# A change to a kernel

A Trainium2 kernel in raw Bass. Each change is traced through the code before it is run; then its result is given, and at the end why.

## The inputs

From the reference program:

~~~python
D_MODEL = 1024
BATCH = 1
SEQ = 512
DEPTH = 1
HEAD_DIM = 64
A_Q_HEADS = 6
A_KV_HEADS = 2
A_GROUPS = A_Q_HEADS // A_KV_HEADS
B_Q_HEADS = 6
B_KV_HEADS = 2
B_GROUPS = B_Q_HEADS // B_KV_HEADS
M_HEADS = 4
N_MEM = 256
GRID_W = 64
Q_BLOCK = 128
WINDOW = 128
ROPE_THETA = 10000.0
N_BRANCHES = 3
N_EXPERTS = 32
TOP_K = 4
D_EXPERT = D_MODEL
SWIGLU_ALPHA = 1.702
SWIGLU_LIMIT = 7.0
MOE_BLOCK = 128
EPS = 1e-6
A_Q = A_Q_HEADS * HEAD_DIM
A_KV = A_KV_HEADS * HEAD_DIM
B_Q = B_Q_HEADS * HEAD_DIM
B_KV = B_KV_HEADS * HEAD_DIM
M_Q = M_HEADS * HEAD_DIM
GATE_W = N_BRANCHES * D_MODEL
IN_WIDTH = A_Q + 2 * A_KV + B_Q + 2 * B_KV + M_Q + GATE_W
kernel_name = "hybrid_gated_gqa_window_memory_moe_encoder"
_drawn_inputs = setup_inputs
def setup_inputs(seed: int = 0) -> dict:
    key = jax.random.key(seed)
    ks = jax.random.split(key, 24)
    f32 = jnp.float32
    w = lambda k, shape, fan_in: jax.random.normal(k, shape, f32) * fan_in ** -0.5
    gain = lambda k, shape: 1.0 + 0.02 * jax.random.normal(k, shape, f32)
    small = lambda k, shape, sc: sc * jax.random.normal(k, shape, f32)
    L = DEPTH
    return {
        "x": jax.random.normal(ks[0], (BATCH, SEQ, D_MODEL), f32),
        "mem": jax.random.normal(ks[1], (BATCH, N_MEM, D_MODEL), f32),
        "norm_mix": gain(ks[2], (L, D_MODEL)),
        "w_in": w(ks[3], (L, D_MODEL, IN_WIDTH), D_MODEL),
        "q_norm_a": gain(ks[4], (L, HEAD_DIM)),
        "k_norm_a": gain(ks[5], (L, HEAD_DIM)),
        "sink_b": small(ks[6], (L, B_Q_HEADS), 0.5),
        "norm_mem": gain(ks[7], (L, D_MODEL)),
        "w_mem_kv": w(ks[8], (L, D_MODEL, 2 * M_Q), D_MODEL),
        "w_branch_a": w(ks[9], (L, A_Q, D_MODEL), A_Q),
        "w_branch_b": w(ks[10], (L, B_Q, D_MODEL), B_Q),
        "w_branch_m": w(ks[11], (L, M_Q, D_MODEL), M_Q),
        "w_out": w(ks[12], (L, D_MODEL, D_MODEL), D_MODEL),
        "norm_ffn": gain(ks[13], (L, D_MODEL)),
        "w_router": w(ks[14], (L, D_MODEL, N_EXPERTS), D_MODEL),
        "b_router": small(ks[15], (L, N_EXPERTS), 0.01),
        "w_gate_up": w(ks[16], (L, N_EXPERTS, D_MODEL, 2 * D_EXPERT), D_MODEL),
        "b_gate_up": small(ks[17], (L, N_EXPERTS, 2 * D_EXPERT), 0.02),
        "w_down": w(ks[18], (L, N_EXPERTS, D_EXPERT, D_MODEL), D_EXPERT),
        "b_down": small(ks[19], (L, N_EXPERTS, D_MODEL), 0.02),
        "norm_final": gain(ks[20], (D_MODEL,)),
    }
def setup_inputs(seed=0):
    import zlib
    import numpy as np
    out = dict(_drawn_inputs(seed))
    spreads = {}
    factors = {'norm_mix': 3.018,
     'q_norm_a': 6.422,
     'k_norm_a': 7.023,
     'sink_b': 61.576,
     'norm_mem': 5.471,
     'b_gate_up': 18.361,
     'b_down': 21.312,
     'norm_final': 8.678,
     'norm_ffn': 4.428,
     'b_router': 6.634}
    for name, (base, spread) in spreads.items():
        noise = np.random.default_rng([zlib.crc32(name.encode()), seed]).standard_normal(out[name].shape)
        drawn = base * np.exp(spread * noise) if base else spread * noise
        out[name] = __import__('jax').numpy.asarray(drawn.astype(out[name].dtype))
    for name, factor in factors.items():
        out[name] = (out[name] * factor).astype(out[name].dtype)
    return out
~~~

## The kernel

This version passes the check below. Parts that the changes do not touch are left out, as marked.

~~~python
from contextlib import ExitStack
import numpy as np
import concourse.bass as bass
from concourse import mybir
ALU = mybir.AluOpType
ACT = mybir.ActivationFunctionType
AX_X = mybir.AxisListType.X
F32 = mybir.dt.float32
F32R = mybir.dt.float32r
BF16 = mybir.dt.bfloat16
I32 = mybir.dt.int32
U32 = mybir.dt.uint32
P = 128
D = 1024
SEQ = 512
TB = SEQ // P
KD = D // P
N_MEM = 256
MB = N_MEM // P
HD = 64
N_Q = 6
GROUPS = 3
M_HEADS = 4
GRID_W = 64
EPS = 1e-6
SCALE = HD ** -0.5
MASKED = -1e30
N_EXP = 32
TOP_K = 4
ALPHA = 1.702
LIMIT = 7.0
SLOTS = 96
MAX_JOBS = (SEQ * TOP_K + N_EXP * (SLOTS - 1)) // SLOTS + 1
MOST_BLOCKS = -(-SEQ // SLOTS)
MIN_PAIRS = SEQ * TOP_K // SLOTS // 2
NJ = MAX_JOBS + MAX_JOBS % 2 + 1
QA, KA, VA = 0, 384, 512
QB, KB, VB = 640, 1024, 1152
QM, GATES = 1280, 1536
COLS = 512
UNIT = KD * COLS
W_ROPE = 4 * TB * HD
def constants():
    pos = np.arange(SEQ, dtype=np.int32)
    def cos_sin(p, d):
        inv = np.float32(10000.0) ** (-np.arange(0, d, 2, dtype=np.float32) / np.float32(d))
        ang = p.astype(np.float32)[:, None] * inv[None, :].astype(np.float32)
        c, s = np.cos(ang), np.sin(ang)
        return np.concatenate([c, c], 1), np.concatenate([-s, s], 1)
# ... lines 50 to 56 left out
    for t in range(TB):
        cols[:, t] = t * P + p
    cols[:, 4] = SEQ + p
    cols[:, 5] = -(SEQ + p)
    cols[:, 6] = p
    cols[:, 7] = 1.0
    before = (p[:, None] < p[None, :]).astype(np.float32)
# ... lines 64 to 69 left out
    def __init__(self, eng, sem, start=0):
        self.eng, self.sem, self.n = eng, sem, start
    def inc(self, ins):
        ins.then_inc(self.sem, 1)
        self.n += 1
    def link(self, ins):
        self.inc(ins)
        self.eng.wait_ge(self.sem, self.n)
def encoder_kernel(nc, x, mem, norm_mix, w_in, q_norm_a, k_norm_a, sink_b, norm_mem, w_mem_kv,
# ... lines 79 to 81 left out
    with ctx:
        KIB = 1024
        base = -(-nc.sbuf_base // 32) * 32
        ctx.enter_context(nc.sbuf_tensor("whole_sbuf", [P, (nc.sbuf_usable_end - base - 64) // 4], F32))
        def sb(name, shape, dt, at):
            return nc.alloc_sbuf_tensor_at(name, shape, dt, offset=base + at)
        def sem(name):
            return ctx.enter_context(nc.semaphore(name))
# ... lines 90 to 98 left out
        probs = sb("probs", [P, TB, COLS], F32, 120 * KIB)
        y_hi = sb("y_hi", [P, KD, SEQ], F32R, 96 * KIB)
        y_lo = sb("y_lo", [P, KD, SEQ], F32R, 112 * KIB)
        h_hi = sb("h_hi", [P, KD, SEQ], F32R, 128 * KIB)
        h_lo = sb("h_lo", [P, KD, SEQ], F32R, 144 * KIB)
        mem_hi = sb("mem_hi", [P, KD, N_MEM], F32R, 160 * KIB)
        mem_lo = sb("mem_lo", [P, KD, N_MEM], F32R, 168 * KIB)
        y_t = sb("y_t", [P, KD, SEQ], F32, 160 * KIB)
        kv_mem = sb("kv_mem", [P, MB, COLS], F32, 166 * KIB)
        merged = sb("merged", [P, TB, D], F32, 160 * KIB)
        h2 = sb("h2", [P, TB, D], F32, 160 * KIB)
        bias_f = sb("bias_f", [96, 3 * D], F32, 176 * KIB)
        q_t = sb("q_t", [P, N_Q, SEQ], F32, 176 * KIB)
        k_t = sb("k_t", [P, SEQ], F32, 188 * KIB)
        probs_t = sb("probs_t", [P, TB, SEQ], F32, 190 * KIB)
        rope_sb = sb("rope_sb", [P, 2, TB, HD], F32, 190 * KIB)
        rope_cos = sb("rope_cos", [P, 512], F32, 194 * KIB)
# ... lines 116 to 125 left out
        def small(name, shape, dt):
            nonlocal at
            t = sb(name, shape, dt, at)
            size = int(np.prod(shape[1:])) * (2 if dt == BF16 else 4)
            at += -(-size // 32) * 32
            return t
# ... lines 132 to 159 left out
        before = small("before", [P, P], F32)
# ... lines 161 to 181 left out
        zeros_e = small("zeros_e", [P, N_EXP], F32)
        assert at <= 128 * KIB
        place_t = sb("place_t", [N_EXP, TB, P], F32, 128 * KIB)
        gate_t = sb("gate_t", [N_EXP, TB, P], F32, 130 * KIB)
        logits_t = sb("logits_t", [N_EXP, TB, P], F32, 132 * KIB)
        xt_hi = sb("xt_hi", [P, KD, SLOTS], F32R, 160 * KIB)
        xt_lo = sb("xt_lo", [P, KD, SLOTS], F32R, 164 * KIB)
        xg = [sb(f"xg{i}", [SLOTS, D], F32, (168 + 4 * i) * KIB) for i in range(2)]
        at_hi = sb("at_hi", [P, KD, SLOTS], F32R, 176 * KIB)
        at_lo = sb("at_lo", [P, KD, SLOTS], F32R, 180 * KIB)
        g_sb = sb("g_sb", [SLOTS, COLS], F32, 184 * KIB)
        sg_sb = sb("sg_sb", [SLOTS, COLS], F32, 186 * KIB)
        act_sb = sb("act_sb", [SLOTS, COLS], F32, 188 * KIB)
        y_sb = sb("y_sb", [SLOTS, D], F32, 190 * KIB)
        slot_hot = sb("slot_hot", [P, TB, SLOTS], F32, 194 * KIB)
        at = 196 * KIB
        place_job = small("place_job", [P, TB, NJ], F32)
        gate_job = small("gate_job", [P, TB, NJ], F32)
        job_hot_b = small("job_hot_b", [96, NJ], BF16)
        expert_b = small("expert_b", [96, 2, SLOTS], BF16)
        slot_rhs = small("slot_rhs", [P, TB, 4], F32)
        slot_miss = small("slot_miss", [SLOTS, 2], F32)
        slot_row = small("slot_row", [SLOTS, 2], I32)
        no_row = small("no_row", [SLOTS, 1], I32)
        sum_row = small("sum_row", [SLOTS, 2], I32)
        slot_gate = small("slot_gate", [SLOTS, 2], F32)
        job_table = small("job_table", [1, 2, 64], I32)
        table_end = small("table_end", [1, 1], F32)
        mark_sb = small("mark_sb", [1, 1], F32)
        assert at <= 200 * KIB
        xf = sb("xf", [P, TB, D], F32, 96 * KIB)
        final_gain = sb("final_gain", [P, D], F32, 112 * KIB)
        final_stat = sb("final_stat", [P, 4, TB], F32, 206 * KIB + 1824)
        f_ss, f_ms, f_rt, f_rstd = (final_stat[:, n, :] for n in range(4))
        ps = ctx.enter_context(nc.psum_tensor("ps", [P, 8, 512], F32))
        h2_rows = nc.dram_tensor("h2_rows", (SEQ + SLOTS, D), F32).ap()
        x_rows = nc.dram_tensor("x_rows", (SEQ + SLOTS, D), F32).ap()
        x_in = [sem(f"x_in{t}") for t in range(TB)]
        mem_in = sem("mem_in")
        const_in = sem("const_in")
        gains_in = sem("gains_in")
        ident_in = sem("ident_in")
        rope_in = sem("rope_in")
        rope_b_in = sem("rope_b_in")
        band_in = sem("band_in")
        bias_in = sem("bias_in")
        raw_in = [sem(f"raw_in{i}") for i in range(2)]
        first_in = sem("first_in")
        part_in = [sem(f"part_in{i}") for i in range(8)]
        x2_in = sem("x2_in")
        router_in = sem("router_in")
        ones_ready = sem("ones_ready")
        pool_chain = sem("pool_chain")
        dve_chain = sem("dve_chain")
        sq_done = sem("sq_done")
        ms_ready = sem("ms_ready")
        rt_ready = sem("rt_ready")
        tr_ps_gain = sem("tr_ps_gain")
        gains_ready = sem("gains_ready")
        rstd_ready = sem("rstd_ready")
        tr_ps = sem("tr_ps")
        h_hi_done = sem("h_hi_done")
        h_lo_done = sem("h_lo_done")
        wh_done = sem("wh_done")
        wl_done = sem("wl_done")
        gemm_ps = sem("gemm_ps")
        proj_done = sem("proj_done")
        rope_done = sem("rope_done")
        band_ready = sem("band_ready")
        q_zero = sem("q_zero")
        qk_ps = sem("qk_ps")
        qk_low = sem("qk_low")
        qk_high = sem("qk_high")
        score_ps = sem("score_ps")
        max_ready = sem("max_ready")
        exp_done = sem("exp_done")
        sink_done = sem("sink_done")
        probs_ready = sem("probs_ready")
        pt_ps = sem("pt_ps")
        pt_done = sem("pt_done")
        y_ps = sem("y_ps")
        y_done = sem("y_done")
        y_hi_done = sem("y_hi_done")
        y_lo_done = sem("y_lo_done")
        gate_done = sem("gate_done")
        gated_done = sem("gated_done")
        merge_done = sem("merge_done")
        mt_ps = sem("mt_ps")
        m_hi_done = sem("m_hi_done")
        m_lo_done = sem("m_lo_done")
        x2_done = sem("x2_done")
        sq2_done = sem("sq2_done")
        ms2_ready = sem("ms2_ready")
        rt2_ready = sem("rt2_ready")
        h2_done = sem("h2_done")
        h2t_ps = sem("h2t_ps")
        h2t_a = sem("h2t_a")
        h2t_d = sem("h2t_d")
        lt_ps = sem("lt_ps")
        lt_sb = sem("lt_sb")
        lg_ps = sem("lg_ps")
        rows_out = sem("rows_out")
        top_ready = sem("top_ready")
        top_exp = sem("top_exp")
        chosen_ready = sem("chosen_ready")
        place_ps = sem("place_ps")
        blocks_ready = sem("blocks_ready")
        blocks_ps = sem("blocks_ps")
        hot_ready = sem("hot_ready")
        hot_ps = sem("hot_ps")
        place_ready = sem("place_ready")
        placet_ps = sem("placet_ps")
        placet_ready = sem("placet_ready")
        jobs_ps = sem("jobs_ps")
        table_ready = sem("table_ready")
        slot_hot_ready = sem("slot_hot_ready")
        slot_ps = sem("slot_ps")
        slot_ready = sem("slot_ready")
        moe_chain = sem("moe_chain")
        xg_in = [sem(f"xg_in{i}") for i in range(2)]
        xt_ps = sem("xt_ps")
        xt_hi_done = sem("xt_hi_done")
        xt_lo_done = sem("xt_lo_done")
        g_ready = sem("g_ready")
        sg_ready = sem("sg_ready")
        act_clamped = sem("act_clamped")
        act_ready = sem("act_ready")
        at_ps = sem("at_ps")
        at_hi_done = sem("at_hi_done")
        at_lo_done = sem("at_lo_done")
        y_ready = sem("y_ready")
        added = sem("added")
        marked = sem("marked")
        rows_kept = sem("rows_kept")
        xf_in = [sem(f"xf_in{t}") for t in range(TB)]
        fgain_in = sem("fgain_in")
        fsq_done = sem("fsq_done")
        fms_ready = sem("fms_ready")
        frt_ready = sem("frt_ready")
        out_ready = sem("out_ready")
        out_done = sem("out_done")
        w_in_k = w_in[0].rearrange("(k p) n -> p k n", p=P)
        w_kv_k = w_mem_kv[0].rearrange("(k p) n -> p k n", p=P)
        w_out_k = w_out[0].rearrange("(k p) n -> p k n", p=P)
        def kview(t, k, n):
            return t[:, 0:k * n].rearrange("p (k n) -> p k n", k=k)
        def unit_parts(u):
            r = kview(raw[u % 2], KD, COLS)
            if u < 3:
                return [(r, w_in_k[:, :, u * COLS:(u + 1) * COLS])]
            if u == 3:
                return [(r, w_kv_k)]
            if u >= 16:
                return [(r, w_out_k[:, :, (u - 16) * COLS:(u - 15) * COLS])]
            half, branch = (u - 4) // 2 // 3, (u - 4) // 2 % 3
            if u % 2 == 0:
                c = GATES + branch * D + half * COLS
                return [(r, w_in_k[:, :, c:c + COLS])]
            n = slice(half * COLS, (half + 1) * COLS)
            if branch == 2:
                return [(r[:, 0:2, :], w_branch_m[0].rearrange("(k p) n -> p k n", p=P)[:, :, n])]
            w = (w_branch_a, w_branch_b)[branch][0].rearrange("(g j d) n -> g d j n", g=2, d=HD)
            return [(r[HD * g:HD * (g + 1), 0:GROUPS, :], w[g][:, :, n]) for g in range(2)]
        UNITS = 18
        BANK = [0 if u == 3 else 4 * (u % 2) for u in range(18)]
        UNIT_K = [KD] * 4 + [KD, 3, KD, 3, KD, 2] * 2 + [KD, KD]
        UNIT_TB = [TB, TB, TB, MB] + [TB] * 14
        GEMMS = [0]
        for n in UNIT_TB:
            GEMMS.append(GEMMS[-1] + n)
        RAW_BASE, loads = [], [0, 0]
        for u in range(UNITS):
            loads[u % 2] += 16 * len(unit_parts(u))
            RAW_BASE.append(loads[u % 2])
        def halves(u):
            mid = (UNIT_K[u] + 1) // 2
            return ((0, mid), (mid, UNIT_K[u]))
        def split_high(act, u):
            if u >= 2:
                act.wait_ge(gemm_ps, GEMMS[u - 1])
            for a, b in halves(u):
                act.wait_ge(*((first_in, 16) if u == a == 0 else (raw_in[u % 2], RAW_BASE[u])))
                nc.scalar.activation(wh[u % 2][:, a * COLS:b * COLS], raw[u % 2][:, a * COLS:b * COLS],
                                     ACT.Copy).then_inc(wh_done, 1)
        def split_low(dve, u, parts=(0, 1)):
            for n in parts:
                a, b = halves(u)[n]
                dve.wait_ge(wh_done, 2 * u + n + 1)
                nc.vector.tensor_tensor(wl[u % 2][:, a * COLS:b * COLS], raw[u % 2][:, a * COLS:b * COLS],
                                        wh[u % 2][:, a * COLS:b * COLS].bitcast(F32), ALU.subtract).then_inc(wl_done, 1)
        HEADS = [("a", GROUPS * g + j, g, j) for g in range(2) for j in range(GROUPS)]
        HEADS += [("m", m // 2 + GROUPS * (m % 2), m % 2, 6 + m // 2) for m in range(M_HEADS)]
        HEADS += [("b", GROUPS * g + j, g, GROUPS + j) for g in range(2) for j in range(GROUPS)]
        NH = len(HEADS)
        FIRST = {n: "amb".index(HEADS[n][0]) for n in range(NH) if n == 0 or HEADS[n][0] != HEADS[n - 1][0]}
        FIRST_B = M_HEADS + N_Q
        WIDTH = {"m": N_MEM, "a": SEQ, "b": 3 * P}
        PAIRS = (GROUPS, M_HEADS // 2, GROUPS)
        PREP_BANKS = [0, 4, 7, 11]
        PREP_LOW = [0, 4, 7, 11]
        PREP_HIGH = [0, 3, 5, 8]
        def window(qb):
            lo, hi = max(qb - 1, 0), min(qb + 2, TB)
            return lo, hi, lo - (qb - 1)
        wgu = w_gate_up[0].rearrange("e (k p) n -> e p k n", p=P)
        wdn = w_down[0].rearrange("e (k p) n -> e p k n", p=P)
        PARTS, HALF = 12, UNIT // 2
        RAW_SLOTS, SPLIT_SLOTS = 8, 6
        LEAD = 4
        def expert_part(e, p):
            c, f = p // 2, p % 2
            if c < 4:
                n = (c % 2) * D + (c // 2) * COLS
                return wgu[e, :, 4 * f:4 * f + 4, n:n + COLS]
            k = 4 * (c - 4) + 2 * f
            return wdn[e, :, k:k + 2, :]
        def half_of(ring, m, slots):
            m = m % slots
            return ring[m // 2][:, (m % 2) * HALF:(m % 2 + 1) * HALF]
        def raw_part(m):
            t = half_of(raw, m, RAW_SLOTS)
            return t.rearrange("p (k n) -> p k n", n=COLS if m % PARTS < 8 else D)
        W1, G1 = 2 * UNITS, GEMMS[UNITS]
        def wait_low(eng, i, m):
            eng.wait_ge(wl_done, i * (2 * PARTS) + (W1 + m + 1))
        def wait_raw(eng, i, m):
            eng.wait_ge(part_in[m % RAW_SLOTS], i * 48 + 16 * (m // RAW_SLOTS + 1))
        CHAIN, FIRST_CHAIN = 3, 1
        block = ctx.enter_context(nc.Block())
        @block.sync
        def _(sp):
            sp.dma_start(ident[:], fixed[:, 0:P]).then_inc(ident_in, 16)
            for t in range(TB):
                sp.dma_start(x_sb[:, t, :], x[0, t * P:(t + 1) * P, :]).then_inc(x_in[t], 16)
            def load_unit(u):
                if u >= 2:
                    sp.wait_ge(wl_done, 2 * (u - 1))
                for dst, src in unit_parts(u):
                    sp.dma_start(dst, src).then_inc(raw_in[u % 2], 16)
            mid = KD // 2
            sp.dma_start(kview(raw[0], KD, COLS)[:, 0:mid, :], w_in_k[:, 0:mid, 0:COLS]).then_inc(first_in, 16)
# ... lines 423 to 448 left out
            for m in range(4):
                sp.wait_ge(wl_done, 2 * (UNITS - 1 + m // 2))
                sp.dma_start(raw_part(m), expert_part(0, m)).then_inc(part_in[m], 16)
            sp.dma_start(h2_rows[SEQ:SEQ + SLOTS, :], x[0, 0:SLOTS, :]).then_inc(rows_out, 16)
            sp.wait_ge(wl_done, 2 * UNITS + 1)
            sp.dma_start(raw_part(8), expert_part(0, 8)).then_inc(part_in[0], 16)
# ... lines 455 to 459 left out
            def load_part(e, i, m):
                if m >= RAW_SLOTS:
                    wait_low(sp, i, m - RAW_SLOTS)
                sp.dma_start(raw_part(m), expert_part(e, m % PARTS)).then_inc(part_in[m % RAW_SLOTS], 16)
            sp.wait_ge(table_ready, 1)
            for m in range(9, RAW_SLOTS + LEAD):
                load_part(0, 0, m)
            sp.wait_ge(xg_in[0], 16)
            for m in (6, 7):
                load_part(0, 0, m)
# ... lines 470 to 473 left out
            with sp.Fori(0, pairs_but_one) as i:
                for b in range(2):
                    e = sp.value_load(job_table[0:1, 0, bass.ds(i * 2 + b + 2, 1)], min_val=0, max_val=N_EXP - 1)
                    for p in range(PARTS):
                        load_part(e, i, 2 * PARTS + b * PARTS + p)
# ... lines 479 to 490 left out
        def _(act):
# ... lines 492 to 510 left out
            def take_mem():
                for q in range(KD // 2):
                    act.wait_ge(tr_ps, KD + q + 1)
                    for k in (2 * q, 2 * q + 1):
                        ins = nc.scalar.activation(mem_hi[:, k, :], ps[:, 4 + q, (k % 2) * N_MEM:(k % 2 + 1) * N_MEM], ACT.Identity,
                                                   scale=gains[:, KD + k:KD + k + 1])
                    ins.then_inc(h_hi_done, 1)
            def take_proj(u, pieces, row=0):
                for t in range(UNIT_TB[u]):
                    if u == 0 and t == 2:
                        take_mem()
                    act.wait_ge(gemm_ps, GEMMS[u] + t + 1)
                    for dst, a, b in pieces(t):
                        src, n = ps[:, BANK[u] + t, a:b], b - a
                        if n == N_Q * HD:
                            dst = dst.rearrange("p (j g d) -> p g j d", g=2, d=HD)
                            src = src.rearrange("p (g j d) -> p g j d", g=2, d=HD)
                        ins = nc.scalar.activation(dst, src, ACT.Copy, scale=row_rstd[:, row + t:row + t + 1])
                    ins.then_inc(proj_done, 1)
# ... lines 530 to 537 left out
            def prepare(b):
                for j in range(PAIRS[b]):
                    act.wait_ge(qk_ps, PREP_BANKS[b] + j + 1)
                    nc.scalar.activation(q_t[0:HD, j, :], ps[0:HD, 4 + j, :], ACT.Copy).then_inc(qk_low, 1)
                act.wait_ge(qk_ps, PREP_BANKS[b + 1])
                nc.scalar.activation(k_t[:], ps[:, 4 + PAIRS[b], :], ACT.Copy).then_inc(qk_low, 1)
# ... lines 544 to 557 left out
            def take_probs_t(n):
                kind = HEADS[n][0]
                if n:
                    act.wait_ge(y_ps, n)
                for qb in range(TB):
                    act.wait_ge(pt_ps, TB * n + qb + 1)
                    lo, hi = window(qb)[:2] if kind == "b" else (0, WIDTH[kind] // P)
                    nc.scalar.activation(probs_t[:, lo:hi, qb * P:(qb + 1) * P],
                                         ps[:, 4 + qb % 2, 0:(hi - lo) * P].rearrange("p (c q) -> p c q", q=P),
                                         ACT.Copy).then_inc(pt_done, 1)
            def take_y(n):
                half, chunk = HEADS[n][2:]
                act.wait_ge(y_ps, n + 1)
                nc.scalar.activation(y_t[HD * half:HD * (half + 1), chunk, :], ps[HD * half:HD * (half + 1), 6 + n % 2, :],
                                     ACT.Copy).then_inc(y_done, 1)
# ... lines 573 to 589 left out
                if n == 1:
                    split_high(act, 5)
            act.wait_ge(y_done, NH)
            nc.scalar.activation(y_hi[:], y_t[:], ACT.Copy).then_inc(y_hi_done, 1)
            def take_merged(ks):
                for k in ks:
                    act.wait_ge(mt_ps, k + 1)
                    nc.scalar.activation(h_hi[:, k, :], ps[:, k, :], ACT.Copy).then_inc(m_hi_done, 1)
            for i in range(6):
                g = 4 + 2 * i
                for t in range(TB):
                    act.wait_ge(gemm_ps, GEMMS[g] + t + 1)
                    if i:
                        act.wait_ge(gated_done, TB * (i - 1) + t + 1)
                    nc.scalar.activation(gate_sb[:, t, :], ps[:, t, :], ACT.Sigmoid, scale=row_rstd[:, t:t + 1]).then_inc(gate_done, 1)
                if i == 5:
                    take_merged(range(KD // 2))
                split_high(act, g + 2)
                split_high(act, g + 3)
            take_merged(range(KD // 2, KD))
            def moe_high(i, m):
                wait_raw(act, i, m)
                if m >= SPLIT_SLOTS or not isinstance(i, int):
                    act.wait_ge(gemm_ps, i * (2 * PARTS) + (G1 + m - SPLIT_SLOTS + 1))
                nc.scalar.activation(half_of(wh, m, SPLIT_SLOTS), half_of(raw, m, RAW_SLOTS), ACT.Copy).then_inc(wh_done, 1)
            def square(t):
                act.wait_ge(x2_done, TB + t + 1)
                if t:
                    act.wait_ge(sq2_done, t)
                nc.scalar.activation(ps[:, 2:4, :], x2[:, t, :].rearrange("p (a n) -> p a n", a=2), ACT.Square,
                                     accum_out=row_ss[:, t:t + 1]).then_inc(sq2_done, 1)
                act.wait_ge(ms2_ready, t + 1)
                nc.scalar.activation(row_rt[:, t:t + 1], row_ms[:, t:t + 1], ACT.Sqrt).then_inc(rt2_ready, 1)
            def take_h2(t):
                act.wait_ge(h2t_ps, t + 1)
                if t:
                    act.wait_ge(lt_ps, t)
                nc.scalar.activation(h2_t[:, 0:4, :], ps[:, 0, :].rearrange("p (k m) -> p k m", k=4),
                                     ACT.Copy).then_inc(h2t_a, 1)
            act.wait_ge(gemm_ps, GEMMS[17])
            for m in range(2):
                moe_high(0, m)
            for t in range(TB):
                square(t)
                if t == TB - 1:
                    act.wait_ge(gemm_ps, GEMMS[UNITS])
                    moe_high(0, 2)
                if t:
                    take_h2(t - 1)
            for m in range(3, LEAD):
                moe_high(0, m)
            take_h2(TB - 1)
            for t in range(TB):
                act.wait_ge(top_ready, t + 1)
                nc.scalar.activation(top_e[:, t, :], top_v[:, t, 0:TOP_K], ACT.Exp, bias=top_neg[:, t:t + 1],
                                     accum_out=top_sum[:, t:t + 1]).then_inc(top_exp, 1)
            def take_xt(n, h):
                act.wait_ge(xt_ps, n * 2 + h + 1)
                nc.scalar.activation(xt_hi[:, 4 * h:4 * h + 4, :], ps[:, 7 - h, 0:4 * SLOTS].rearrange("p (k m) -> p k m", k=4),
                                     ACT.Copy).then_inc(xt_hi_done, 1)
            act.wait_ge(table_ready, 1)
            take_xt(0, 0)
            take_xt(0, 1)
            n_pairs = act.value_load(job_table[0:1, 1, 0:1], min_val=MIN_PAIRS, max_val=NJ // 2)
            with act.Fori(0, n_pairs) as i:
                for b in range(2):
                    j = i * 2 + b
                    def take_act(h):
                        act.wait_ge(at_ps, j * 2 + h + 1)
                        nc.scalar.activation(at_hi[:, 4 * h:4 * h + 4, :], ps[:, 7 - h, 0:4 * SLOTS].rearrange("p (k m) -> p k m", k=4),
                                             ACT.Copy).then_inc(at_hi_done, 1)
                    for p in range(PARTS):
                        if p == 6 or p == 10:
                            take_act(p // 10)
                        moe_high(i, b * PARTS + p + LEAD)
                        if p == 2 or p == 6:
                            act.wait_ge(g_ready, j * 2 + p // 6 + 1)
                            nc.scalar.activation(sg_sb[:], g_sb[:], ACT.Sigmoid, scale=ALPHA).then_inc(sg_ready, 1)
                        if p >= 10:
                            take_xt(j + 1, p - 10)
                    act.wait_ge(gemm_ps, j * PARTS + (G1 + PARTS))
                    act.wait_ge(added, j * 16 + 16)
                    act.wait_ge(slot_ready, j + 1)
                    for n in range(2):
                        nc.scalar.activation(y_sb[:, n * COLS:(n + 1) * COLS], ps[0:SLOTS, 4 + n, :], ACT.Copy,
                                             scale=slot_gate[:, b:b + 1]).then_inc(y_ready, 1)
            for t in range(TB):
                act.wait_ge(xf_in[t], 16)
                nc.scalar.activation(ps[:, 2 * t:2 * t + 2, :], xf[:, t, :].rearrange("p (a n) -> p a n", a=2), ACT.Square,
                                     accum_out=f_ss[:, t:t + 1]).then_inc(fsq_done, 1)
                act.wait_ge(fms_ready, t + 1)
                nc.scalar.activation(f_rt[:, t:t + 1], f_ms[:, t:t + 1], ACT.Sqrt).then_inc(frt_ready, 1)
        @block.gpsimd
        def _(pool):
            step = Tally(pool, pool_chain)
            pool.dma_start(band[:, 0:2, :], fixed[:, 3 * P + 8:5 * P + 8].rearrange("p (a n) -> p a n", a=2)).then_inc(band_in, 16)
            pool.dma_start(ident_b[:], fixed[:, 0:P]).then_inc(band_in, 16)
            nc.gpsimd.memset(ones[:], 1.0)
            nc.gpsimd.memset(band[:, 2, :], MASKED).then_inc(ones_ready, 1)
            for g in range(3):
                rows = slice(N_EXP * g, N_EXP * (g + 1))
                pool.dma_start(bias_f[rows, 0:2 * D], b_gate_up[0]).then_inc(bias_in, 16)
                pool.dma_start(bias_f[rows, 2 * D:3 * D], b_down[0]).then_inc(bias_in, 16)
            pool.wait_ge(bias_in, 96)
            def to_parts(rows):
                step.inc(nc.gpsimd.tensor_copy(bias_gu[rows, :], bias_f[rows, 0:2 * D]))
                step.link(nc.gpsimd.tensor_copy(bias_down[rows, :], bias_f[rows, 2 * D:3 * D]))
            def take_off(rows):
                step.inc(nc.gpsimd.tensor_tensor(bias_f[rows, 0:2 * D], bias_f[rows, 0:2 * D], bias_gu[rows, :], ALU.subtract))
                step.link(nc.gpsimd.tensor_tensor(bias_f[rows, 2 * D:3 * D], bias_f[rows, 2 * D:3 * D], bias_down[rows, :],
                                                  ALU.subtract))
            to_parts(slice(0, 96))
            for lo in (32, 64):
                take_off(slice(lo, lo + 32))
                to_parts(slice(lo, lo + 32))
            take_off(slice(64, 96))
            to_parts(slice(64, 96))
            nc.gpsimd.memset(q_t[:], 0.0).then_inc(q_zero, 1)
            def gather(n, s):
                nc.gpsimd.indirect_dma_start(out=xg[s][:], out_offset=None, in_=h2_rows,
                                             in_offset=bass.IndirectOffsetOnAxis(ap=slot_row[:, s:s + 1], axis=0)).then_inc(xg_in[s], 16)
            def mark(marks):
                pool.wait_ge(marked, marks + 2)
                nc.gpsimd.tensor_tensor(mark_sb[:], ones[0:1, 0:1], ones[0:1, 0:1], ALU.mult).then_inc(marked, 1)
            pool.dma_start(x_rows[SEQ:SEQ + SLOTS, :], x[0, 0:SLOTS, :]).then_inc(added, 16)
            pool.wait_ge(rows_out, 16 * (1 + 2 * TB))
            nc.gpsimd.memset(mark_sb[:], 0.0).then_inc(marked, 1)
            nc.gpsimd.memset(no_row[:], 0).then_inc(marked, 1)
            nc.gpsimd.memset(sum_row[:], 0).then_inc(rows_kept, 1)
            pool.wait_ge(slot_ready, 1)
            gather(0, 0)
            n_pairs = pool.value_load(job_table[0:1, 1, 0:1], min_val=MIN_PAIRS, max_val=NJ // 2)
            pool.wait_ge(marked, 2)
            with pool.Fori(0, n_pairs) as i:
                for b in range(2):
                    j = i * 2 + b
                    pool.wait_ge(rows_kept, j + 1)
                    nc.gpsimd.tensor_tensor(sum_row[:, b:b + 1], slot_row[:, b:b + 1], no_row[:], ALU.add).then_inc(rows_kept, 1)
                    pool.wait_ge(slot_ready, j + 2)
                    mark(j * 2)
                    gather(j + 1, 1 - b)
                    pool.wait_ge(y_ready, j * 2 + 2)
                    pool.wait_ge(added, j * 16 + 16)
                    pool.wait_ge(rows_kept, j + 2)
                    mark(j * 2 + 1)
                    nc.gpsimd.indirect_dma_start(out=x_rows, out_offset=bass.IndirectOffsetOnAxis(ap=sum_row[:, b:b + 1], axis=0),
                                                 in_=y_sb[:], in_offset=None, compute_op=ALU.add).then_inc(added, 16)
            pool.wait_ge(added, n_pairs * 32 + 16)
            for s in range(2):
                pool.wait_ge(xg_in[s], n_pairs * 16 + 16 * (1 - s))
        @block.vector
        def _(dve):
            step = Tally(dve, dve_chain)
            dve.wait_ge(tr_ps_gain, 1)
            nc.vector.tensor_copy(gains[:], ps[:, 0, 0:2 * KD]).then_inc(gains_ready, 1)
            dve.wait_ge(gains_ready, 1)
            for k in range(KD):
                dve.wait_ge(h_hi_done, k + 1)
                nc.vector.scalar_tensor_tensor(out=h_lo[:, k, :], in0=ps[:, k, :], scalar=gains[:, k:k + 1],
                                               in1=h_hi[:, k, :].bitcast(F32), op0=ALU.mult, op1=ALU.subtract).then_inc(h_lo_done, 1)
            split_low(dve, 0)
            split_low(dve, 1)
            dve.wait_ge(sq_done, TB + MB)
            nc.vector.tensor_scalar(row_ms[:, 0:6], row_ss[:, 0:6], 1.0 / D, EPS, ALU.mult, ALU.add).then_inc(ms_ready, 1)
            dve.wait_ge(rt_ready, 1)
            nc.vector.reciprocal(row_rstd[:, 0:6], row_rt[:, 0:6]).then_inc(rstd_ready, 1)
            for q in range(KD // 2):
                dve.wait_ge(h_hi_done, KD + q + 1)
                for k in (2 * q, 2 * q + 1):
                    ins = nc.vector.scalar_tensor_tensor(out=mem_lo[:, k, :], in0=ps[:, 4 + q, (k % 2) * N_MEM:(k % 2 + 1) * N_MEM],
                                                         scalar=gains[:, KD + k:KD + k + 1], in1=mem_hi[:, k, :].bitcast(F32),
                                                         op0=ALU.mult, op1=ALU.subtract)
                ins.then_inc(h_lo_done, 1)
            split_low(dve, 2)
            dve.wait_ge(rope_in, 16 * 10)
            dve.wait_ge(proj_done, TB)
            step.link(nc.vector.tensor_tensor(squares[:], proj[:, :, 0:COLS], proj[:, :, 0:COLS], ALU.mult))
            step.link(nc.vector.tensor_reduce(head_ss[:], squares[:].rearrange("p t (h d) -> p (t h) d", d=HD), AX_X, ALU.add))
            nc.vector.tensor_scalar(head_ss[:], head_ss[:], 1.0 / HD, EPS, ALU.mult, ALU.add).then_inc(ms_ready, 1)
            dve.wait_ge(rt_ready, 2)
            step.link(nc.vector.reciprocal(head_ss[:], head_rt[:]))
            heads = [proj[:, t, 0:COLS].rearrange("p (h d) -> p h d", d=HD) for t in range(TB)]
            for t in range(TB):
                step.inc(nc.vector.tensor_tensor(heads[t], heads[t],
                                                 head_ss[:, 8 * t:8 * t + 8].rearrange("p (h a) -> p h a", a=1).to_broadcast([P, 8, HD]), ALU.mult))
            dve.wait_ge(dve_chain, step.n)
            for t in range(TB):
                step.inc(nc.vector.tensor_tensor(heads[t], heads[t], head_gain[:], ALU.mult))
            dve.wait_ge(dve_chain, step.n)
            def rotate(t, c0, table, by_cos, by_sin, groups):
                v = proj[:, t, c0:c0 + COLS]
                w = HD // groups // 2
                step.inc(nc.vector.tensor_tensor(by_cos[:].rearrange("p (h d) -> p h d", d=HD), v.rearrange("p (h d) -> p h d", d=HD),
                                                 table[:, 0, t, :].rearrange("p (h d) -> p h d", h=1).to_broadcast([P, 8, HD]), ALU.mult))
                for s in range(2):
                    o = by_sin[:].rearrange("p (h g s w) -> p h g s w", g=groups, s=2, w=w)[:, :, :, s, :]
                    a = v.rearrange("p (h g s w) -> p h g s w", g=groups, s=2, w=w)[:, :, :, 1 - s, :]
                    m = table[:, 1, t, :].rearrange("p (h g s w) -> p h g s w", h=1, g=groups, s=2, w=w)[:, :, :, s, :]
                    step.inc(nc.vector.tensor_tensor(o, a, m.to_broadcast([P, 8, groups, w]), ALU.mult))
                dve.wait_ge(dve_chain, step.n)
                total = nc.vector.tensor_tensor(v, by_cos[:], by_sin[:], ALU.add)
                if table is rope_b and t == TB - 1:
                    total.then_inc(rope_done, 1)
                else:
                    step.link(total)
            for t in range(TB):
                rotate(t, QA, rope_sb, rope_cos, rope_sin, 2)
            nc.vector.tensor_scalar(sinks8[:], sinks[:].rearrange("p (h a) -> p h a", a=1).to_broadcast([P, N_Q, TB]), 1.0 / SCALE, None,
                                    ALU.mult).then_inc(rope_done, 1)
            split_low(dve, 3)
            split_low(dve, 4)
            def prepare(b):
                for j in range(PAIRS[b]):
                    dve.wait_ge(qk_ps, PREP_BANKS[b] + j + 1)
                    nc.vector.tensor_copy(q_t[HD:P, GROUPS + j, :], ps[HD:P, 4 + j, :]).then_inc(qk_high, 1)
            def maxima(n, half):
                kind, h = HEADS[n][:2]
                qs = slice(2 * half, 2 * half + 2)
                dve.wait_ge(score_ps, TB * n + 2 * half + 2)
                m = head_max[:, n % 2, qs]
                step.link(nc.vector.tensor_reduce(m, ps[:, qs, 0:WIDTH[kind]], AX_X, ALU.max))
                if kind == "b":
                    step.link(nc.vector.tensor_tensor(m, m, sinks8[:, h, qs], ALU.max))
                nc.vector.tensor_scalar(neg_max[:, n % 2, qs], m, -SCALE, None, ALU.mult).then_inc(max_ready, 1)
            def normalise(n, half):
                kind = HEADS[n][0]
                qs = slice(2 * half, 2 * half + 2)
                total = row_sum[:, n % 2, qs]
                dve.wait_ge(exp_done, TB * n + 2 * half + 2)
                if kind == "b":
                    dve.wait_ge(sink_done, 2 * (n - FIRST_B) + half + 1)
                    step.link(nc.vector.tensor_tensor(total, total, sink_exp[:, n % 2, qs], ALU.add))
                step.link(nc.vector.reciprocal(row_inv[:, n % 2, qs], total))
                for qb in range(2 * half, 2 * half + 2):
                    p = probs[:, qb, 0:WIDTH[kind]]
                    nc.vector.tensor_scalar(p, p, row_inv[:, n % 2, qb:qb + 1], None, ALU.mult).then_inc(probs_ready, 1)
            dve.wait_ge(q_zero, 1)
            for n in range(NH):
                if n in FIRST:
                    if n:
                        dve.wait_ge(score_ps, TB * n)
                    prepare(FIRST[n])
                for half in range(2):
                    maxima(n, half)
                for half in range(2):
                    normalise(n, half)
                if n < TB:
                    dve.wait_ge(proj_done, 3 * TB)
                    if n == 0:
                        dve.wait_ge(rope_b_in, 16)
                    rotate(n, QB, rope_b, rope_b_cos, rope_b_sin, 1)
# ... lines 841 to 845 left out
            def take_merged(ks):
                for k in ks:
                    dve.wait_ge(m_hi_done, k + 1)
                    nc.vector.tensor_tensor(h_lo[:, k, :], ps[:, k, :], h_hi[:, k, :].bitcast(F32), ALU.subtract).then_inc(m_lo_done, 1)
# ... lines 850 to 873 left out
            def moe_low(i, m):
                dve.wait_ge(wh_done, i * (2 * PARTS) + (W1 + m + 1))
                nc.vector.tensor_tensor(half_of(wl, m, SPLIT_SLOTS), half_of(raw, m, RAW_SLOTS),
                                        half_of(wh, m, SPLIT_SLOTS).bitcast(F32), ALU.subtract).then_inc(wl_done, 1)
            def add_x(n, t):
                dve.wait_ge(gemm_ps, GEMMS[16 + n] + t + 1)
                v = x2[:, t, n * COLS:(n + 1) * COLS]
                nc.vector.tensor_tensor(v, v, ps[:, 4 * n + t, :], ALU.add).then_inc(x2_done, 1)
            def norm_h2(t):
                dve.wait_ge(sq2_done, t + 1)
                nc.vector.tensor_scalar(row_ms[:, t:t + 1], row_ss[:, t:t + 1], 1.0 / D, EPS, ALU.mult, ALU.add).then_inc(ms2_ready, 1)
                dve.wait_ge(rt2_ready, t + 1)
                step.link(nc.vector.reciprocal(row_rstd[:, t:t + 1], row_rt[:, t:t + 1]))
                nc.vector.scalar_tensor_tensor(out=h2[:, t, :], in0=x2[:, t, :], scalar=row_rstd[:, t:t + 1], in1=ffn_gain[:],
                                               op0=ALU.mult, op1=ALU.mult).then_inc(h2_done, 1)
            def take_h2(t):
                dve.wait_ge(h2t_ps, t + 1)
                if t:
                    dve.wait_ge(lt_ps, t)
                nc.vector.tensor_copy(h2_t[:, 4:8, :], ps[:, 1, :].rearrange("p (k m) -> p k m", k=4)).then_inc(h2t_d, 1)
            def add_router_bias(t):
                dve.wait_ge(lt_ps, t + 1)
                nc.vector.tensor_scalar(logits_t[:, t, :], ps[0:N_EXP, 4 + t, 0:P], router_b[:, 0:1], None, ALU.add).then_inc(lt_sb, 1)
            def take_top(t):
                dve.wait_ge(lg_ps, t + 1)
                step.link(nc.vector.tensor_copy(logits[:, t, :], ps[:, 4 + t, P:P + N_EXP]))
                step.link(nc.vector.max(top_v[:, t, :], logits[:, t, :]))
                step.inc(nc.vector.max_index(top_i[:, t, :], top_v[:, t, :], logits[:, t, :]))
                nc.vector.tensor_scalar(top_neg[:, t:t + 1], top_v[:, t, 0:1], -1.0, None, ALU.mult).then_inc(top_ready, 1)
            experts = counter[:, 0:N_EXP].rearrange("p (e k) -> p e k", k=1).to_broadcast([P, N_EXP, TOP_K])
            def choose(t):
                dve.wait_ge(dve_chain, step.n)
                step.link(nc.vector.tensor_copy(top_if[:, t, :], top_i[:, t, :]))
                step.link(nc.vector.tensor_tensor(one_hot[:, t, :, :], experts,
                                                  top_if[:, t:t + 1, 0:TOP_K].to_broadcast([P, N_EXP, TOP_K]), ALU.is_equal))
                step.link(nc.vector.tensor_reduce(chosen[:, t, :], one_hot[:, t, :, :], AX_X, ALU.add))
                ins = nc.vector.tensor_tensor(chosen_sum[:, t + 1, :], chosen_sum[:, t, :], chosen[:, t, :], ALU.add)
                if t == TB - 1:
                    ins.then_inc(chosen_ready, 1)
                else:
                    step.inc(ins)
# ... lines 915 to 917 left out
            def first_slots():
                dve.wait_ge(dve_chain, step.n)
                for t in range(TB):
                    nc.vector.tensor_scalar(slot_hot[:, t, :], counter[:, 0:SLOTS], place[:, t, 0:1], None, ALU.is_equal)
                nc.vector.tensor_copy(slot_rhs[:, :, 2:3], route_gate[:, :, 0:1]).then_inc(slot_hot_ready, 1)
            def take_slots(n, s, chain):
                dve.wait_ge(slot_ps, n + 1)
                nc.vector.tensor_scalar(slot_miss[:, s:s + 1], ps[0:SLOTS, 7, 1:2], cols[0:SLOTS, 5:6], cols[0:SLOTS, 4:5],
                                        ALU.mult, ALU.add).then_inc(moe_chain, 1)
                nc.vector.tensor_copy(slot_gate[:, s:s + 1], ps[0:SLOTS, 7, 2:3])
                dve.wait_ge(moe_chain, chain)
                nc.vector.tensor_tensor(slot_row[:, s:s + 1], slot_miss[:, s:s + 1], ps[0:SLOTS, 7, 0:1], ALU.add).then_inc(slot_ready, 1)
            dve.wait_ge(x2_in, 16 * TB)
            for t in range(TB):
# ... lines 932 to 1002 left out
            def make_slots(n, s):
                for t in range(TB):
                    nc.vector.tensor_scalar(slot_hot[:, t, :], counter[:, 0:SLOTS], place_job[:, t, bass.ds(n, 1)], None, ALU.is_equal)
                nc.vector.tensor_copy(expert_b[:, s, :], job_hot_b[:, bass.ds(n, 1)].to_broadcast([96, SLOTS]))
                nc.vector.tensor_copy(slot_rhs[:, :, 2:3], gate_job[:, :, bass.ds(n, 1)]).then_inc(slot_hot_ready, 1)
            def low_t(dst, hi, h, done, ready, value):
                dve.wait_ge(ready, value)
                nc.vector.tensor_tensor(dst[:, 4 * h:4 * h + 4, :], ps[:, 7 - h, 0:4 * SLOTS].rearrange("p (k m) -> p k m", k=4),
                                        hi[:, 4 * h:4 * h + 4, :].bitcast(F32), ALU.subtract).then_inc(done, 1)
# ... lines 1012 to 1063 left out
        def _(pe):
            def three(bank, hi, lo, w_hi, w_lo, start, stop):
                nc.tensor.matmul(bank, hi, w_hi, start=start, stop=False)
                nc.tensor.matmul(bank, hi, w_lo, start=False, stop=False)
                return nc.tensor.matmul(bank, lo, w_hi, start=False, stop=stop)
            def gemm(u, hi, lo, free, ks=None, ready=None):
                n_k = UNIT_K[u]
# ... lines 1071 to 1084 left out
            def turn(bank, col, src):
                n = src.shape[0]
                return nc.tensor.transpose(ps[0:src.shape[1], bank, col:col + n], src, ident[0:n, 0:n])
# ... lines 1088 to 1124 left out
            def scores(n, qb):
# ... lines 1126 to 1137 left out
                if kind == "b":
                    lo, hi, off = window(qb)
                    nc.tensor.matmul(ps[:, qb, off * P:(off + hi - lo) * P], q_b, k_t[:, lo * P:hi * P],
                                     start=True, stop=False, skip_group_check=True)
                    nc.tensor.matmul(ps[:, qb, 0:P], ident_b[:], band[:, 0 if qb else 2, :],
                                     start=False, stop=False, skip_group_check=True)
                    last = nc.tensor.matmul(ps[:, qb, 2 * P:3 * P], ident_b[:], band[:, 1 if qb < TB - 1 else 2, :],
                                            start=False, stop=True, skip_group_check=True)
                else:
                    keys = k_t[:, (chunk - 6) * N_MEM:(chunk - 5) * N_MEM] if kind == "m" else k_t[:]
                    last = nc.tensor.matmul(ps[:, qb, 0:WIDTH[kind]], q_b, keys, start=True, stop=True)
                last.then_inc(score_ps, 1)
            def turn_probs(n, qb):
                kind = HEADS[n][0]
                pe.wait_ge(probs_ready, TB * n + qb + 1)
                if qb >= 2 or n:
                    pe.wait_ge(pt_done, TB * n + qb - 1)
                lo, hi, off = window(qb) if kind == "b" else (0, WIDTH[kind] // P, 0)
                for c in range(hi - lo):
                    last = turn(4 + qb % 2, c * P, probs[:, qb, (off + c) * P:(off + c + 1) * P])
                last.then_inc(pt_ps, 1)
# ... lines 1159 to 1188 left out
            def turn_merged(ks, free):
                if ks[0]:
                    pe.wait_ge(merge_done, 4 * TB)
                for k in ks:
                    free(k)
                    for t in range(TB):
                        last = turn(k, t * P, merged[:, t, k * P:(k + 1) * P])
                    last.then_inc(mt_ps, 1)
            for i in range(6):
                def gate_bank(t):
                    if i == 0:
                        pe.wait_ge(exp_done, TB * NH)
                    else:
                        pe.wait_ge(gate_done, TB * (i - 1) + t + 1)
                def branch_bank(t):
                    if i == 0:
                        pe.wait_ge(y_lo_done, 1)
                    else:
                        pe.wait_ge(gated_done, TB * (i - 1) + t + 1)
# ... lines 1208 to 1217 left out
            def turn_h2(t):
                pe.wait_ge(h2_done, t + 1)
                if t:
                    pe.wait_ge(h2t_a, t)
                    pe.wait_ge(h2t_d, t)
                for k in range(KD):
                    last = turn(k // 4, (k % 4) * P, h2[:, t, k * P:(k + 1) * P])
                last.then_inc(h2t_ps, 1)
            def route(t):
                pe.wait_ge(router_in, 64)
                pe.wait_ge(h2t_a, t + 1)
                pe.wait_ge(h2t_d, t + 1)
                for k in range(KD):
                    last = nc.tensor.matmul(ps[0:N_EXP, 4 + t, 0:P], router_w[:, k, :], h2_t[:, k, :], start=k == 0, stop=k == KD - 1)
                last.then_inc(lt_ps, 1)
            def turn_logits(t):
                pe.wait_ge(lt_sb, t + 1)
                turn(4 + t, P, logits_t[:, t, :]).then_inc(lg_ps, 1)
            def router_between(t):
                if t == 2:
                    turn_h2(0)
                if t == 3:
                    route(0)
                    turn_h2(1)
# ... lines 1242 to 1248 left out
            def slots(n):
                pe.wait_ge(slot_hot_ready, n + 1)
                for t in range(TB):
                    last = nc.tensor.matmul(ps[0:SLOTS, 7, 0:4], slot_hot[:, t, :], slot_rhs[:, t, :], start=t == 0, stop=t == TB - 1)
                last.then_inc(slot_ps, 1)
            pe.wait_ge(chosen_ready, 1)
            nc.tensor.matmul(ps[:, 0, 0:(TB + 1) * N_EXP], ones[:], chosen_sum[:].rearrange("p t e -> p (t e)"), start=True, stop=False,
                             skip_group_check=True)
            nc.tensor.matmul(ps[:, 0, 0:P], before[:], chosen[:].rearrange("p t e -> p (t e)"), start=False, stop=True,
                             skip_group_check=True).then_inc(place_ps, 1)
            pe.wait_ge(blocks_ready, 3)
# ... lines 1260 to 1275 left out
            def turn_tokens(s, h):
                for k in range(4):
                    last = turn(7 - h, k * SLOTS, xg[s][:, (4 * h + k) * P:(4 * h + k + 1) * P])
                last.then_inc(xt_ps, 1)
            def bias(bank, s, table, n):
                nc.tensor.matmul(bank, expert_b[:, s, :], table[:, n:n + COLS], start=True, stop=False)
            pe.wait_ge(slot_ready, 1)
            pe.wait_ge(table_ready, 1)
            pe.wait_ge(xg_in[0], 16)
            turn_tokens(0, 0)
            turn_tokens(0, 1)
            n_pairs = pe.value_load(job_table[0:1, 1, 0:1], min_val=MIN_PAIRS, max_val=NJ // 2)
            with pe.Fori(0, n_pairs) as i:
                for b in range(2):
                    j = i * 2 + b
                    def turn_act(h):
                        pe.wait_ge(act_ready, j * 2 + h + 1)
                        for k in range(4):
                            last = turn(7 - h, k * SLOTS, act_sb[:, k * P:(k + 1) * P])
                        last.then_inc(at_ps, 1)
                    for p in range(PARTS):
                        c, f = p // 2, p % 2
                        h_w, l_w = half_of(wh, p + b * PARTS, SPLIT_SLOTS), half_of(wl, p + b * PARTS, SPLIT_SLOTS)
                        if c < 4:
# ... lines 1300 to 1304 left out
                            for k in range(4):
                                kk, w = 4 * f + k, slice(k * COLS, (k + 1) * COLS)
                                last = three(ps[0:SLOTS, c, :], xt_hi[:, kk, :], xt_lo[:, kk, :], h_w[:, w], l_w[:, w], False, kk == KD - 1)
                            last.then_inc(gemm_ps, 1)
                        else:
# ... lines 1310 to 1316 left out
                            for k in range(2):
                                kk = 4 * (c - 4) + 2 * f + k
                                for n in range(2):
                                    w = slice(k * D + n * COLS, k * D + (n + 1) * COLS)
                                    last = three(ps[0:SLOTS, 4 + n, :], at_hi[:, kk, :], at_lo[:, kk, :], h_w[:, w], l_w[:, w], False, kk == KD - 1)
                                if p == 9 and k == 0:
                                    turn_act(1)
# ... lines 1324 to 1329 left out
                        if p == 9:
                            pe.wait_ge(xg_in[1 - b], i * 16 + (16 if b == 0 else 32))
                            turn_tokens(1 - b, 0)
                        if p == 10:
                            turn_tokens(1 - b, 1)
_INS = ["x", "mem", "norm_mix", "w_in", "q_norm_a", "k_norm_a", "sink_b", "norm_mem", "w_mem_kv", "w_branch_a", "w_branch_b",
        "w_branch_m", "w_out", "norm_ffn", "w_router", "b_router", "w_gate_up", "b_gate_up", "w_down", "b_down", "norm_final"]
def kernel(**inputs):
    import concourse.bacc as bacc
    from concourse.bass_utils import run_bass_kernel_spmd
    nc = bacc.Bacc("TRN2", target_bir_lowering=False, num_devices=1)
    fixed, rope = constants()
    arrays, args = {}, []
    for name, a in [(n, inputs[n]) for n in _INS] + [("fixed", fixed), ("rope", rope)]:
        a = np.ascontiguousarray(a)
        arrays[f"in_{name}"] = a
        args.append(nc.dram_tensor(f"in_{name}", a.shape, mybir.dt.from_np(a.dtype), kind="ExternalInput").ap())
    out = nc.dram_tensor("out_x", (1, SEQ, D), F32, kind="ExternalOutput").ap()
# ... lines 1348 to 1351 left out
~~~

## The check

Each version is built for the chip and then run in the instruction-level simulator with its race detector on. The run must end, and the outputs must be finite and agree with the reference within bounds. A version can fail by a data race, a semaphore race, a deadlock, NaN or inf, wrong values, a read of memory that it has not written, or a refusal by the build. The simulator fills memory that was never written with NaN and refuses most reads of bytes that still belong to an earlier tile. The race detector takes semaphore waits and drains, with what follows from them, as order. Queue order serves between TensorE's matmuls and transposes, except in the row-tile case below; on another engine it does not order a compute instruction's write after an earlier compute instruction's read, whatever the distance. It also counts as data races, when nothing orders them, two engines on one PSUM bank and 32-partition quadrant, reads included; two matmuls from different row tiles of one tiling mode into one bank and quadrant; and two Pool instructions in which different Q7 cores both read or both write the same 16 partitions, the cores being counted from each operand's start partition. A wait on an engine's compute instruction covers its earlier compute instructions. Most reads of SBUF or PSUM bytes last written under another tensor's name are refused, padding included.

## Change 1, to the kernel above

~~~diff
--- before.py
+++ after.py
@@ -299,6 +299,7 @@
         slot_ready = sem("slot_ready")
         moe_chain = sem("moe_chain")
         xg_in = [sem(f"xg_in{i}") for i in range(2)]
+        xg_clear = sem("xg_clear")
         xt_ps = sem("xt_ps")
         xt_hi_done = sem("xt_hi_done")
         xt_lo_done = sem("xt_lo_done")
@@ -707,7 +708,8 @@
             nc.gpsimd.memset(q_t[:], 0.0).then_inc(q_zero, 1)
             def gather(n, s):
                 nc.gpsimd.indirect_dma_start(out=xg[s][:], out_offset=None, in_=h2_rows,
-                                             in_offset=bass.IndirectOffsetOnAxis(ap=slot_row[:, s:s + 1], axis=0)).then_inc(xg_in[s], 16)
+                                             in_offset=bass.IndirectOffsetOnAxis(ap=slot_row[:, s:s + 1], axis=0),
+                                             bounds_check=SEQ - 1, oob_is_err=False).then_inc(xg_in[s], 16)
             def mark(marks):
                 pool.wait_ge(marked, marks + 2)
                 nc.gpsimd.tensor_tensor(mark_sb[:], ones[0:1, 0:1], ones[0:1, 0:1], ALU.mult).then_inc(marked, 1)
@@ -716,7 +718,10 @@
             nc.gpsimd.memset(mark_sb[:], 0.0).then_inc(marked, 1)
             nc.gpsimd.memset(no_row[:], 0).then_inc(marked, 1)
             nc.gpsimd.memset(sum_row[:], 0).then_inc(rows_kept, 1)
+            for s in range(2):
+                nc.gpsimd.memset(xg[s][:], 0.0).then_inc(xg_clear, 1)
             pool.wait_ge(slot_ready, 1)
+            pool.wait_ge(xg_clear, 2)
             gather(0, 0)
             n_pairs = pool.value_load(job_table[0:1, 1, 0:1], min_val=MIN_PAIRS, max_val=NJ // 2)
             pool.wait_ge(marked, 2)
~~~

### Trace

1. Hunk by hunk.
   - Hunk 1 adds a semaphore, `xg_clear`.
   - Hunk 2 gives the Pool gather from `h2_rows` into `xg[s]` the arguments `bounds_check=SEQ - 1, oob_is_err=False`; indices are `slot_row[:, s:s+1]`.
   - Hunk 3 adds two Pool memsets of `xg[0]` and `xg[1]` (96 partitions, 4096 bytes each), placed after the `rows_out` wait and before `slot_ready`, then a wait `xg_clear >= 2`.

2. `xg_clear`: it is incremented only by the two memsets, 0 to 2, and waited on once at 2. Only the full count passes, so no other increment can meet it. It is never cleared or reused, and the wait stands after both increments on the same queue. No hang and no semaphore race.

3. Gather bound: `take_slots` makes `slot_row = token sum + (SEQ + p) - (SEQ + p) * hit`. A filled slot gives a token 0..511; an empty one gives SEQ + p, 512..607. With bound 511 the empty slots are now skipped. What do their rows of `xg` hold?
   - Job 0 in `xg[0]` and job 1 in `xg[1]`: zeros from the memsets.
   - Job 2 in `xg[0]`, and later ones: zeros or a token row left by an earlier gather, finite either way.
   
   Bytes are last written under the name `xg`, so `turn_tokens` reads nothing unwritten.

4. Do stale rows reach the output? An empty slot has `slot_hot` column 0 for every token, so `slot_gate` is 0, and `y_sb` becomes 0 times a finite value. `sum_row` still holds 512..607 for it, and the scatter passes no `bounds_check`, so it adds zero to the spare rows of `x_rows`. Tokens 0..511 are untouched. Values agree.

5. Gather against memset order: `pool.wait_ge(xg_clear, 2)` precedes `gather(0, 0)`, and `gather(1, 1)` comes later on the queue, behind that wait. Memset on SBUF is legal for Pool. Both memsets start at partition 0, so each Q7 core keeps its own 16 partitions, and the two buffers are disjoint. Closed.

6. Who owned the memset bytes before? `h2` is `[P, TB, D]` F32 at 160 KiB, 4 KiB per t:
   - t=2 is 168..172 KiB, exactly `xg[0]`.
   - t=3 is 172..176 KiB, exactly `xg[1]`.
   
   Writers of `h2` are DVE `norm_h2(t)`; readers are the store to `h2_rows` and PE `turn_h2(t)`, which transposes `h2[:, t, k*P:(k+1)*P]` for k = 0..7.

7. What stands before the memsets on Pool? `pool.wait_ge(rows_out, 16 * (1 + 2 * TB))` is 144: one spare-row load to DRAM (16) and eight further stores (128). That many completions cover the DMA reads of `h2` and, through what they waited for, the DVE writes. Does it cover PE's reads? `turn_h2(3)` waits `h2_done >= 4` and signals `h2t_ps`. The printed waiters of `h2t_ps` are the ACT and DVE `take_h2`, neither a producer of `rows_out`. The stores' own lines fall in the left-out part of the SP block, and nothing printed ties them to `h2t_ps`.

8. Was the old first writer safe? `gather(0, 0)` stood behind `slot_ready >= 1`. That value needs `slot_ps`, which needs `slot_hot_ready`, and back through the placement to `chosen_ready`, which needs `choose(3)`, `lg_ps` 4, `lt_ps` 4 and `h2t_a`/`h2t_d` 4, hence `h2t_ps` 4. The old order therefore ran through every transpose. The memsets are issued before that wait and get none of it.

9. Trip by trip: after `h2_done` reaches 4, the SP store of row block 3 and PE `turn_h2(3)` both become ready. PE must also wait `h2t_a >= 3` and `h2t_d >= 3`. Pool goes on when the stores land and writes 172..176 KiB. No semaphore runs from PE to Pool. For t=2 the case is the same: `turn_h2(2)` reads 168..172 KiB, and no printed wait puts it before the `xg[0]` memset. The DMA fixed cost of about 2 µs in the Trainium skill's DMA page makes PE likely to be first in time, but time is not an order for the detector.

10. Weighing: the gather bound, values and new semaphore close. The memsets of `xg` against PE's transposes of `h2[:, 2:4]` are an unordered write after read across engines. If PE were late it would also read bytes under another name, but that depends on timing, while the missing order holds on every schedule. The one reservation is the left-out store lines. Forecast: a data race between the Pool memsets and the TensorE reads of `h2`.

Verdict before the run: it fails with a data race (chance of passing: 8 in 100).

### Result

The version failed with a data race.

~~~text
RaceCondition: Single-core race (core 0)
WRITE(xg0_145) without proper synchronization with prior op READ(h2_75) which is PE instruction #1943, but this WRITE is only synchronized with PE instructions through #1933.
Prior Instruction I-5302 :  PE Matmult wait:S[h2t_d]>=2 out=[dt.float32@ps_set:[[4096, 128], [1, 128]]] in=[dt.float32@ident_109_set:[[128, 128], [1, 128]], dt.float32@h2_75_set+2048:[[4096, 128], [1, 128]]] start_tensor_calc=True stop_tensor_calc=True is_transpose=True tile_size=(128, 128) tile_position=(0, 0) 
Current Instruction I-1605 :  PL Memset out=[dt.float32@xg0_145_set:[[1024, 96], [1, 1024]]] mode=Const constant=0  update:S[xg_clear]++1
~~~

## Trying a fix

Steps 6 to 9 found it. The prior op, PE #1943, reads `h2` at element 2048, so it is `turn_h2(2)` with k = 0. The current memset writes `xg[0]` there, synchronized with PE only through #1933. Step 8's `slot_ready` wait supplies the order for both memsets.

~~~diff
--- before.py
+++ after.py
@@ -719,7 +719,7 @@
             nc.gpsimd.memset(no_row[:], 0).then_inc(marked, 1)
             nc.gpsimd.memset(sum_row[:], 0).then_inc(rows_kept, 1)
+            pool.wait_ge(slot_ready, 1)
             for s in range(2):
                 nc.gpsimd.memset(xg[s][:], 0.0).then_inc(xg_clear, 1)
-            pool.wait_ge(slot_ready, 1)
             pool.wait_ge(xg_clear, 2)
             gather(0, 0)
~~~

`slot_ready >= 1` follows the slot matmuls, which follow every `h2` transpose on PE, so both memsets come after the reads of row blocks 2 and 3. `xg_clear` still reaches 2 before `gather(0, 0)`, and nothing that raises `slot_ready` to 1 needs the memsets, so no cycle arises. The remaining risks are a left-out tenant of 172 to 176 KiB and the bounded gather itself, whose first run to the end this would be. Both look small. Chance of passing: 90 in 100.

The patched version passed the check.

The pass confirms that the moved wait orders both memsets after the `h2` transposes, and it shows no left-out tenant in conflict; the patched version was not run on a chip. The calls that make the first slots lie in left-out lines, so the chain from the transposes to `slot_ready` is read only in part from the printed code and rests on the pass for the rest. The patch cures the fault and keeps every part of the change. It gives up the overlap of the memsets with routing, which is more order than they need: a wait for `chosen_ready` before them would also follow every transpose.

## Why change 1 failed

Engines are ordered only by semaphores and what follows from them, which is a Trainium skill rule. The 144 counted on `rows_out` are DMA completions and say nothing of later TensorE reads. Before the change, `slot_ready` protected these bytes, since its chain needs all four `h2t_ps` increments.

A chip is exposed too: a late PE could transpose zeros in place of the first 96 rows of a block of `h2`. No run on a chip shows whether or how often that happens.

The trace in hindsight. The forecast was right, by the right cause. Steps 6 to 8 decided it: the overlap, the insufficient 144, and the order formerly inherited from `slot_ready`.

Step 9's "No semaphore runs from PE to Pool" holds for direct waits before the memsets. The message shows Pool synchronized with earlier PE work by an indirect path, which stops short of the read.

Step 7 rested on the left-out store lines. The message settles that doubt for t = 2; the same gap for t = 3 and `xg[1]` is likely but not named. The patched version keeps the bounded gather, the stale rows and `xg_clear`, and its pass supports the closures of steps 2 to 5 in the simulator.

To carry over. When an initialising write to reused SBUF is added ahead of an existing wait, list every engine that read or wrote the old tensor in those bytes and find an ordering path from each last access; a DMA completion count covers the DMA's own accesses and what was ordered before its issue, not another engine's read that nothing orders before that issue.
